# A change to a kernel

A Trainium2 kernel in Tile. Each change is traced through the code before it is run; then its result is given, and at the end why.

## The inputs

From the reference program:

~~~python
D_MODEL = 2048
BATCH = 1
SEQ = 512
DEPTH = 1
ATT_HEADS = 16
ATT_KV_HEADS = 2
HEAD_DIM = 64
ATT_WIDTH = ATT_HEADS * HEAD_DIM
KV_WIDTH = ATT_KV_HEADS * HEAD_DIM
GROUP = ATT_HEADS // ATT_KV_HEADS
WINDOW = 128
BLOCK = 128
ROT_DIM = HEAD_DIM // 4
ROPE_THETA = 500000.0
HG_HEADS = 8
HG_EXPAND = 128
HG_HEAD_V = 128
HG_F_WIDTH = HG_HEADS * HG_EXPAND
HG_V_WIDTH = HG_HEADS * HG_HEAD_V
CHUNK = 64
N_LB = DEPTH + 1
FFN_HIDDEN = ((8 * D_MODEL // 3 + 255) // 256) * 256
N_MOD = 6
IN_COLS = ATT_WIDTH + 2 * KV_WIDTH + 2 * HG_F_WIDTH + 2 * HG_V_WIDTH + 2 * D_MODEL
EPS = 1e-6
kernel_name = "hybrid_swa_sink_hgrn2_gated_block"
_drawn_inputs = setup_inputs
def setup_inputs(seed: int = 0) -> dict:
    key = jax.random.key(seed)
    ks = jax.random.split(key, 20)
    f32 = jnp.float32
    nrm = lambda k, shape, scale: (jax.random.normal(k, shape, f32) * scale)
    gain = lambda k, shape: 1.0 + 0.05 * jax.random.normal(k, shape, f32)
    offsets = jax.random.randint(ks[2], (BATCH, 1), 0, 4096, dtype=jnp.int32)
    positions = (offsets + jnp.arange(SEQ, dtype=jnp.int32)[None, :]).astype(jnp.int32)
    return {
        "x": nrm(ks[0], (BATCH, SEQ, D_MODEL), 1.0),
        "c": nrm(ks[1], (BATCH, D_MODEL), 1.0),
        "positions": positions,
        "w_ada": nrm(ks[3], (DEPTH, D_MODEL, N_MOD * D_MODEL), 0.5 * D_MODEL ** -0.5),
        "b_ada": nrm(ks[4], (DEPTH, N_MOD * D_MODEL), 0.02),
        "g_pre_mix": gain(ks[5], (DEPTH, D_MODEL)),
        "g_post_mix": gain(ks[6], (DEPTH, D_MODEL)),
        "g_pre_ffn": gain(ks[7], (DEPTH, D_MODEL)),
        "g_post_ffn": gain(ks[8], (DEPTH, D_MODEL)),
        "w_in": nrm(ks[9], (DEPTH, D_MODEL, IN_COLS), D_MODEL ** -0.5),
        "attn_sinks": nrm(ks[10], (DEPTH, ATT_HEADS), 1.0),
        "w_attn_proj": nrm(ks[11], (DEPTH, ATT_WIDTH, D_MODEL), ATT_WIDTH ** -0.5),
        "hg_lower_bounds": nrm(ks[12], (N_LB, HG_F_WIDTH), 0.5),
        "hg_norm": gain(ks[13], (DEPTH, HG_HEAD_V)),
        "w_hgrn_proj": nrm(ks[14], (DEPTH, HG_V_WIDTH, D_MODEL), HG_V_WIDTH ** -0.5),
        "w_out": nrm(ks[15], (DEPTH, D_MODEL, D_MODEL), D_MODEL ** -0.5),
        "w_ffn_in": nrm(ks[16], (DEPTH, D_MODEL, 2 * FFN_HIDDEN), D_MODEL ** -0.5),
        "w_ffn_out": nrm(ks[17], (DEPTH, FFN_HIDDEN, D_MODEL), FFN_HIDDEN ** -0.5),
    }
def setup_inputs(seed=0):
    import zlib
    import numpy as np
    out = dict(_drawn_inputs(seed))
    spreads = {}
    factors = {'g_post_ffn': 2.677, 'attn_sinks': 5.022, 'hg_lower_bounds': 4.117, 'hg_norm': 3.365}
    for name, (base, spread) in spreads.items():
        noise = np.random.default_rng([zlib.crc32(name.encode()), seed]).standard_normal(out[name].shape)
        drawn = base * np.exp(spread * noise) if base else spread * noise
        out[name] = __import__('jax').numpy.asarray(drawn.astype(out[name].dtype))
    for name, factor in factors.items():
        out[name] = (out[name] * factor).astype(out[name].dtype)
    return out
~~~

## The kernel

This version passes the check below. Parts that the changes do not touch are left out, as marked.

~~~python
import math
from contextlib import ExitStack
import concourse.bass as bass
import concourse.tile as tile
from concourse import mybir
from concourse._compat import with_exitstack
F32 = mybir.dt.float32
F32R = mybir.dt.float32r
I32 = mybir.dt.int32
AF = mybir.ActivationFunctionType
ALU = mybir.AluOpType
AX = mybir.AxisListType
P = 128
S = 512
NTB = S // P
D = 2048
KC = D // P
HID = 5632
HC = HID // P
HG = 8
EPS = 1e-6
LEVELS = (32, 16, 8, 4, 2, 1, 64)
GRP = 4
NGRP = HC // GRP
DVE_KC = 4
MAGIC = 12582912.0
TWO_PI = 2.0 * math.pi
C1 = 6.28125
C2 = 0.0019350051879882812
C3 = TWO_PI - C1 - C2
PI_DOWN = 3.1415925
FIRST = {"ident": P, "ones": P, "c": KC, "gpre": 2 * KC, "bada": 2 * KC}
REST = {"amask": 256, "hmask": 6 * 32, "sink": 16, "lb": 2 * HG, "hgain": 1, "invf": 8}
class _Background:
    def __init__(self):
        self.waiting, self.live, self.now, self.width = [], [], 0, 2
    def add(self, chain):
        task = [chain, 0]
        self.waiting.append(task)
        return task
    def _step(self, task):
        try:
            task[1] = self.now + (next(task[0]) or 1)
        except StopIteration:
            self.live.remove(task)
            task[0] = None
    def tick(self):
        self.now += 1
        while self.waiting and len(self.live) < self.width:
            task = self.waiting.pop(0)
            task[1] = self.now
            self.live.append(task)
        for task in self.live:
            if task[1] <= self.now:
                self._step(task)
                return
    def finish(self, tasks=None):
        while (self.live or self.waiting) if tasks is None else any(t[0] is not None for t in tasks):
            self.tick()
@with_exitstack
def kernel_body(
    ctx: ExitStack,
    tc: tile.TileContext,
    x: bass.AP,
    first_c: bass.AP,
    rest_c: bass.AP,
    pos: bass.AP,
    ada_r: bass.AP,
    ada_l: bass.AP,
    bada_l: bass.AP,
    g_post: bass.AP,
    w_qa: bass.AP,
    w_kv: bass.AP,
    w_ih: bass.AP,
    w_hg: bass.AP,
    w_gate: bass.AP,
    w_ap: bass.AP,
    w_hp: bass.AP,
    w_out: bass.AP,
    w_fi: bass.AP,
    w_fo: bass.AP,
    out: bass.AP,
):
    nc = tc.nc
    bg = _Background()
    ctx.enter_context(tc.manual_schedule(engines={mybir.EngineType.PE}))
    PSUM = bass.MemoryType.PSUM
    const = ctx.enter_context(tc.tile_pool(name="const", bufs=1))
    actx = ExitStack()
    actp = actx.enter_context(tc.tile_pool(name="actp", bufs=1))
    staging = ExitStack()
    stage = staging.enter_context(tc.tile_pool(name="stage", bufs=3))
    dram = ctx.enter_context(tc.tile_pool(name="dram", bufs=1, space=bass.MemoryType.DRAM))
    banks = ExitStack()
    psum = {
        "acc": banks.enter_context(tc.tile_pool(name="psa", bufs=5, space=PSUM)),
        "bg": banks.enter_context(tc.tile_pool(name="psb", bufs=3, space=PSUM)),
    }
    def acc_bank():
        return psum["acc"].tile([P, 512], F32, name="acc", tag="acc")
    def bg_bank():
        return psum["bg"].tile([P, 512], F32, name="bg", tag="bg" if psum["bg"] is not psum["acc"] else "acc")
    ahead = [20]
    def load_w(ap, width=1024):
        with tc.high_priority(offset=ahead[0]):
            raw = stage.tile([P, 1024], F32, name="wraw", tag="wraw")
            hi = stage.tile([P, 1024], F32R, name="whi", tag="whi")
            lo = stage.tile([P, 1024], F32R, name="wlo", tag="wlo")
            nc.sync.dma_start(raw[:, :width], ap)
            nc.scalar.copy(out=hi[:, :width], in_=raw[:, :width])
            nc.vector.tensor_tensor(
                out=lo[:, :width], in0=raw[:, :width], in1=hi[:, :width].bitcast(F32), op=ALU.subtract
            )
        return hi, lo
    def split(hi, lo, src):
        nc.scalar.copy(out=hi, in_=src)
        nc.vector.tensor_tensor(out=lo, in0=src, in1=hi.bitcast(F32), op=ALU.subtract)
    def mm3(pt, a, b, first, last):
        (ahi, alo), (bhi, blo) = a, b
        nc.tensor.matmul(pt, lhsT=ahi, rhs=bhi, start=first, stop=False)
        nc.tensor.matmul(pt, lhsT=ahi, rhs=blo, start=False, stop=False)
        nc.tensor.matmul(pt, lhsT=alo, rhs=bhi, start=False, stop=last)
    def tblock(wap, idx, xs, tok=slice(0, S)):
        pt = acc_bank()[:, tok]
        nk = len(xs)
        for half in range(nk // 8):
            whi, wlo = load_w(wap[idx * (nk // 8) + half])
            for j in range(8):
                k = half * 8 + j
                cs = slice(j * P, (j + 1) * P)
                mm3(pt, (whi[:, cs], wlo[:, cs]), (xs[k][0][:, tok], xs[k][1][:, tok]), k == 0, k == nk - 1)
                if j % 2:
                    bg.tick()
        return pt
    def nunit(wap, idx0, xs, evac, tbs=range(NTB)):
        pts = {tb: acc_bank() for tb in tbs}
        nk = len(xs)
        for t in range(nk // 2):
            whi, wlo = load_w(wap[idx0 + t])
            for tb in tbs:
                ts_ = slice(tb * P, (tb + 1) * P)
                for j in range(2):
                    k = 2 * t + j
                    cs = slice(j * 512, (j + 1) * 512)
                    mm3(pts[tb], (xs[k][0][:, ts_], xs[k][1][:, ts_]), (whi[:, cs], wlo[:, cs]),
                        k == 0, k == nk - 1)
                if t == nk // 2 - 1:
                    evac(tb, pts[tb])
                bg.tick()
    apair = [(actp.tile([P, 2, S], F32R, name=f"ahi{k}"), actp.tile([P, 2, S], F32R, name=f"alo{k}")) for k in range(KC // 2)]
    acts = [(apair[k // 2][0][:, k % 2], apair[k // 2][1][:, k % 2]) for k in range(KC)]
    right = ExitStack()
    vp = right.enter_context(tc.tile_pool(name="vp", bufs=1, side="right"))
    first = const.tile([P, sum(FIRST.values())], F32, name="first")
    rest = vp.tile([P, sum(REST.values())], F32, name="rest")
    pos_i = vp.tile([P, NTB], I32, name="pos_i")
# ... lines 157 to 170 left out
    ab = const.tile([P, 2, 2, KC], F32, name="ab")
    def rstd(ss, n, width, pool):
        r = pool.tile([P, width], F32, name="rstd", tag="rstd", bufs=2)
        nc.vector.tensor_scalar(out=r, in0=ss, scalar1=1.0 / n, scalar2=EPS, op0=ALU.mult, op1=ALU.add)
        nc.scalar.activation(out=r, in_=r, func=AF.Sqrt)
        nc.vector.reciprocal(out=r, in_=r)
        return r
    lb = const.tile([P, HG], F32, name="lb")
    oml = const.tile([P, HG], F32, name="oml")
    cos_t = const.tile([P, NTB, 8], F32, name="cos_t")
    sin_t = const.tile([P, NTB, 8], F32, name="sin_t")
    def prep_tables(pool):
        mx = pool.tile([P, HG], F32, name="lbm")
        e = pool.tile([P, 2, HG], F32, name="lbe")
        nc.vector.tensor_tensor(out=mx, in0=lbr[:, 0], in1=lbr[:, 1], op=ALU.max)
        for i in range(2):
            nc.vector.tensor_tensor(out=e[:, i], in0=lbr[:, i], in1=mx, op=ALU.subtract)
        nc.scalar.activation(out=e, in_=e, func=AF.Exp)
        nc.vector.tensor_tensor(out=mx, in0=e[:, 0], in1=e[:, 1], op=ALU.add)
        nc.vector.reciprocal(out=mx, in_=mx)
        nc.vector.tensor_tensor(out=lb, in0=e[:, 0], in1=mx, op=ALU.mult)
        nc.vector.tensor_scalar(out=oml, in0=lb, scalar1=-1.0, scalar2=1.0, op0=ALU.mult, op1=ALU.add)
        pf = pool.tile([P, NTB], F32, name="posf")
        ang = pool.tile([P, NTB, 8], F32, name="ang")
        n = pool.tile([P, NTB, 8], F32, name="angn")
        nc.vector.tensor_copy(pf, pos_i)
        for tb in range(NTB):
            nc.vector.tensor_scalar(out=ang[:, tb], in0=invf, scalar1=pf[:, tb:tb + 1], scalar2=None, op0=ALU.mult)
        for m in (4096.0, 1.0):
            nc.vector.tensor_scalar(out=n, in0=ang, scalar1=1.0 / (m * TWO_PI), scalar2=MAGIC,
                                    op0=ALU.mult, op1=ALU.add)
            nc.vector.tensor_scalar(out=n, in0=n, scalar1=MAGIC, scalar2=None, op0=ALU.subtract)
            for cc in (C1, C2, C3):
                nc.vector.scalar_tensor_tensor(out=ang, in0=n, scalar=-m * cc, in1=ang,
                                               op0=ALU.mult, op1=ALU.add)
        nc.vector.tensor_scalar(out=ang, in0=ang, scalar1=PI_DOWN, scalar2=-PI_DOWN, op0=ALU.min, op1=ALU.max)
        nc.scalar.activation(out=sin_t, in_=ang, func=AF.Sin)
        nc.scalar.activation(out=n, in_=ang, func=AF.Sin, scale=0.5)
        nc.vector.tensor_tensor(out=n, in0=n, in1=n, op=ALU.mult)
        nc.vector.tensor_scalar(out=cos_t, in0=n, scalar1=-2.0, scalar2=1.0, op0=ALU.mult, op1=ALU.add)
    def ada_acc(pool, tiles, kcs, width, bias_row, bufs):
        acc = pool.tile([P, 512], F32, name="adaacc", tag="adaacc", bufs=2)
        nc.vector.memset(acc[:, :width], 0.0)
        nc.gpsimd.dma_start(acc[0:1, :width], bias_row)
        kc = 0
        for ap in tiles:
            t = pool.tile([P, 2048], F32, name="ada", tag="ada", bufs=bufs)
            nc.sync.dma_start(t, ap)
            for j in range(kcs):
                nc.vector.scalar_tensor_tensor(
                    out=acc[:, :width], in0=t[:, j * width:(j + 1) * width], scalar=c_sb[:, kc:kc + 1],
                    in1=acc[:, :width], op0=ALU.mult, op1=ALU.add)
                kc += 1
        return acc
    hT = acts
    q0_banks = [acc_bank() for _ in range(NTB)]
    v_half = [vp.tile([P, NTB, 512], F32, name=f"v{i}") for i in range(2)]
    left = ExitStack()
    kvp = left.enter_context(tc.tile_pool(name="kvp", bufs=1))
    kv = [kvp.tile([P, 512], F32, name=f"kv{i}") for i in range(2)]
    with tc.tile_pool(name="ramp", bufs=1, reuse_waits="tile") as rp:
        xt = rp.tile([P, NTB, D], F32, name="xt")
        ss = rp.tile([P, NTB], F32, name="ss")
        for tb in range(NTB):
            nc.sync.dma_start(xt[:, tb], x[tb * P:(tb + 1) * P])
        nc.sync.dma_start(rest, rest_c)
        nc.sync.dma_start(pos_i, pos)
        c_pad = rp.tile([P, KC, 32], F32, name="c_pad")
        nc.vector.memset(c_pad, 0.0)
        nc.vector.tensor_copy(c_pad[:, :, 0], c_sb)
        nc.vector.tensor_scalar(out=bada1[:, 0], in0=bada1[:, 0], scalar1=1.0, scalar2=None, op0=ALU.add)
        for tb in range(NTB):
            nc.scalar.activation(out=v_half[1].rearrange("p n v -> p (n v)"), in_=xt[:, tb], func=AF.Square, accum_out=ss[:, tb:tb + 1])
            r = rstd(ss[:, tb:tb + 1], D, 1, rp)
            nc.vector.tensor_scalar(out=xt[:, tb], in0=xt[:, tb], scalar1=r, scalar2=None, op0=ALU.mult)
        weights = {}
        def ada_block(k):
            pm = bg_bank()
            part = rp.tile([P, 256], F32, name="part", tag="part", bufs=2)
            for t in range(2):
                wt = rp.tile([P, 2048], F32, name="ada", tag="ada", bufs=4)
                nc.sync.dma_start(wt, ada_r[2 * k + t])
                for j in range(8):
                    kc, g = 8 * t + j, j % 4
                    w = wt[:, j * 256:(j + 1) * 256]
                    if kc == 0:
                        nc.vector.tensor_scalar(out=part, in0=w, scalar1=c_sb[:, 0:1], scalar2=None, op0=ALU.mult)
                    elif kc < DVE_KC:
                        nc.vector.scalar_tensor_tensor(out=part, in0=w, scalar=c_sb[:, kc:kc + 1], in1=part,
                                                       op0=ALU.mult, op1=ALU.add)
                    else:
                        nc.tensor.matmul(pm[32 * g:32 * g + 32, 0:256], lhsT=c_pad[:, kc], rhs=w,
                                         start=(kc < DVE_KC + 4), stop=(kc >= 12), tile_position=(0, 32 * g))
            nc.vector.tensor_tensor(out=part, in0=part, in1=pm[:, 0:256], op=ALU.add)
            return pm, part
        def make_h(k, pm, part):
            for i in range(2):
                nc.tensor.matmul(pm[:, 256 + i:257 + i], lhsT=part[:, i * P:(i + 1) * P], rhs=ones[:, 0:1], start=True, stop=True)
            pt = bg_bank()
            for tb in range(NTB):
                nc.tensor.transpose(pt[:, tb * P:(tb + 1) * P], xt[:, tb, k * P:(k + 1) * P], ident)
            nc.vector.tensor_scalar(out=ab[:, 0, 0, k:k + 1], in0=pm[:, 256:257], scalar1=bada1[:, 0, k:k + 1],
                                    scalar2=gpre[:, 0, k:k + 1], op0=ALU.add, op1=ALU.mult)
            nc.vector.tensor_tensor(out=ab[:, 0, 1, k:k + 1], in0=pm[:, 257:258], in1=bada1[:, 1, k:k + 1], op=ALU.add)
            h = rp.tile([P, S], F32, name="h", tag="h", bufs=2)
            nc.scalar.activation(out=h, in_=pt, func=AF.Identity, scale=ab[:, 0, 0, k:k + 1], bias=ab[:, 0, 1, k:k + 1])
            split(acts[k][0], acts[k][1], h)
        def q_part(k):
            if k % 2 == 0:
                weights["q"] = load_w(w_qa[k // 2])
            qhi, qlo = weights["q"]
            cs = slice((k % 2) * 512, (k % 2) * 512 + 512)
            for tb in range(NTB):
                ts_ = slice(tb * P, (tb + 1) * P)
                mm3(q0_banks[tb], (acts[k][0][:, ts_], acts[k][1][:, ts_]), (qhi[:, cs], qlo[:, cs]), k == 0, k == KC - 1)
        def v_part(k):
            vhi, vlo = load_w(w_ih[k // 2])
            for tb in range(NTB):
                ts_ = slice(tb * P, (tb + 1) * P)
                pv = acc_bank() if tb % 2 == 0 else bg_bank()
                for j in range(2):
                    xh = acts[k - 1 + j]
                    cs = slice(j * 512, j * 512 + 512)
                    mm3(pv, (xh[0][:, ts_], xh[1][:, ts_]), (vhi[:, cs], vlo[:, cs]), j == 0, j == 1)
                dst = v_half[0][:, tb]
                if k == 1:
                    nc.vector.tensor_copy(dst, pv)
                else:
                    nc.vector.tensor_tensor(out=dst, in0=dst, in1=pv, op=ALU.add)
        def kv_part(t):
            whi, wlo = load_w(w_kv[t])
            for half in range(2):
                pk = acc_bank() if half == 0 else bg_bank()
                for i in range(2):
                    tb = 2 * half + i
                    ts_ = slice(tb * P, (tb + 1) * P)
                    for j in range(4):
                        xh = acts[4 * t + j]
                        cs = slice(j * 256, j * 256 + 256)
                        mm3(pk[:, i * 256:i * 256 + 256], (xh[0][:, ts_], xh[1][:, ts_]), (whi[:, cs], wlo[:, cs]),
                            i == 0 and j == 0, i == 1 and j == 3)
                if t == 0:
                    nc.vector.tensor_copy(kv[half], pk)
                else:
                    nc.vector.tensor_tensor(out=kv[half], in0=kv[half], in1=pk, op=ALU.add)
        for k in range(KC + 1):
            if k < KC:
                pm, part = ada_block(k)
            if k > 0:
                q_part(k - 1)
            if k < KC:
                make_h(k, pm, part)
            if k > 0 and k % 2 == 0:
                v_part(k - 1)
            if k > 0 and k % 4 == 0:
                kv_part(k // 4 - 1)
            if k == 4:
                prep_tables(rp)
    ahead[0] = 120
    o_dram = dram.tile([HG, P, S], F32, name="o_dram")
    hp = right.enter_context(tc.tile_pool(name="hgw", bufs=1, side="right"))
    def project(hd):
        pq = tblock(w_hg, hd * 3, hT)
        q = hp.tile([P, S], F32, name="q", tag="q", bufs=4)
        nc.scalar.activation(out=q, in_=pq, func=AF.Sigmoid)
        nc.vector.tensor_tensor(out=q, in0=q, in1=pq, op=ALU.mult)
        pf = tblock(w_hg, hd * 3 + 1, hT)
        f = hp.tile([P, S], F32, name="f", tag="f")
        nc.scalar.activation(out=f, in_=pf, func=AF.Sigmoid)
        nc.vector.tensor_scalar(out=f, in0=f, scalar1=oml[:, hd:hd + 1], scalar2=lb[:, hd:hd + 1],
                                op0=ALU.mult, op1=ALU.add)
        key = hp.tile([P, S], F32, name="key", tag="key", bufs=4)
        nc.vector.tensor_scalar(out=key, in0=f, scalar1=-1.0, scalar2=1.0, op0=ALU.mult, op1=ALU.add)
        nc.scalar.activation(out=f, in_=f, func=AF.Ln)
        b = hp.tile([P, S], F32, name="b", tag="b", bufs=4)
        for tb in range(NTB):
            ts_ = slice(tb * P, (tb + 1) * P)
            nc.vector.tensor_tensor_scan(out=b[:, ts_], data0=ones, data1=f[:, ts_], initial=0.0, op0=ALU.mult, op1=ALU.add)
        return q, key, b
    gates = {}
    def project_g(hd):
        pg = tblock(w_hg, hd * 3 + 2, hT)
        gates[hd] = hp.tile([P, S], F32, name="sg", tag="sg", bufs=3)
        nc.scalar.activation(out=gates[hd], in_=pg, func=AF.Sigmoid)
    def recur(hd, q, key, b):
        bc = b.rearrange("p (n t) -> p n t", t=P)
        vh = v_half[hd // 4][:, :, (hd % 4) * P:(hd % 4 + 1) * P]
        kd = xp.tile([P, 3, P], F32, name="kd", tag="kd", bufs=2)
        nc.vector.tensor_tensor(out=kd, in0=bc[:, 0:3, P - 1:P].broadcast_to([P, 3, P]), in1=bc[:, 0:3], op=ALU.subtract)
        nc.scalar.activation(out=kd, in_=kd, func=AF.Exp)
        nc.vector.tensor_tensor(out=kd, in0=kd, in1=key.rearrange("p (n t) -> p n t", t=P)[:, 0:3], op=ALU.mult)
        qe = xp.tile([P, S], F32, name="qe", tag="qe", bufs=2)
        nc.scalar.activation(out=qe, in_=b, func=AF.Exp)
        ebl = xp.tile([P, NTB], F32, name="ebl", tag="ebl", bufs=2)
        nc.vector.tensor_copy(ebl, qe.rearrange("p (n t) -> p n t", t=P)[:, :, P - 1])
        nc.vector.tensor_tensor(out=qe, in0=qe, in1=q, op=ALU.mult)
        X = xp.tile([P, 7, S], F32, name="X", tag="X", bufs=2)
        for li, m in enumerate(LEVELS):
            bv = b.rearrange("p (n a m) -> p n a m", a=2, m=m)
            xv = X[:, li].rearrange("p (n a m) -> p n a m", a=2, m=m)
            nb = S // (2 * m)
            ref = bv[:, :, 0, m - 1:m].broadcast_to([P, nb, m])
            nc.vector.tensor_tensor(out=xv[:, :, 0], in0=ref, in1=bv[:, :, 0], op=ALU.subtract)
            nc.vector.tensor_tensor(out=xv[:, :, 1], in0=bv[:, :, 1], in1=ref, op=ALU.subtract)
        nc.scalar.activation(out=X, in_=X, func=AF.Exp)
        yield 7 if hd else 10
        pk = bg_bank()
        for tb in range(3):
            nc.tensor.transpose(pk[:, tb * P:(tb + 1) * P], kd[:, tb], ident)
        kdn = xp.tile([P, 3, P], F32, name="kdn", tag="kdn", bufs=2)
        nc.scalar.copy(out=kdn, in_=pk[:, 0:384].rearrange("p (n t) -> p n t", t=P))
        for li, m in enumerate(LEVELS):
            xv = X[:, li].rearrange("p (n a m) -> p n a m", a=2, m=m)
            nc.vector.tensor_tensor(out=xv[:, :, 0], in0=xv[:, :, 0],
                                    in1=key.rearrange("p (n a m) -> p n a m", a=2, m=m)[:, :, 0], op=ALU.mult)
            nc.vector.tensor_tensor(out=xv[:, :, 1], in0=xv[:, :, 1],
                                    in1=q.rearrange("p (n a m) -> p n a m", a=2, m=m)[:, :, 1], op=ALU.mult)
        yield 3
        pu = bg_bank()
        for tb in range(3):
            nc.tensor.matmul(pu[:, tb * P:(tb + 1) * P], lhsT=kdn[:, tb], rhs=vh[:, tb], start=True, stop=True)
        st = xp.tile([P, 3, P], F32, name="st", tag="st", bufs=2)
        nc.scalar.copy(out=st[:, 0], in_=pu[:, 0:P])
        for tb in (1, 2):
            nc.vector.scalar_tensor_tensor(out=st[:, tb], in0=st[:, tb - 1], scalar=ebl[:, tb:tb + 1],
                                           in1=pu[:, tb * P:(tb + 1) * P], op0=ALU.mult, op1=ALU.add)
        yield 5
        sct = scT[hd % 2]
        for tb in range(NTB):
            t0 = tb * P
            pb = bg_bank()
            psv = pb[:, 0:192].rearrange("p (l t) -> p l t", t=32)
            for li in range(6):
                for a in range(4):
                    sub = slice(t0 + 32 * a, t0 + 32 * a + 32)
                    lhs, rhs = (X[:, li + 1, sub], X[:, li + 1, sub]) if li < 5 else (key[:, sub], q[:, sub])
                    nc.tensor.matmul(psv[32 * a:32 * a + 32, li], lhsT=lhs, rhs=rhs, start=True, stop=True,
                                     tile_position=(0, 32 * a))
            for a in (0, 2):
                nc.tensor.matmul(pb[32 * a:32 * a + 32, 192:224], lhsT=X[:, 0, t0 + 32 * a:t0 + 32 * a + 32],
                                 rhs=X[:, 0, t0 + 32 * a + 32:t0 + 32 * a + 64], start=True, stop=True, tile_position=(0, 32 * a))
            nc.tensor.matmul(pb[0:64, 256:320], lhsT=X[:, 6, t0:t0 + 64], rhs=X[:, 6, t0 + 64:t0 + P], start=True, stop=True)
            pm = xp.tile([P, 6, 32], F32, name="pm", tag="tmp", bufs=2)
            nc.vector.tensor_tensor(out=pm, in0=psv, in1=hmask, op=ALU.mult)
            for a in range(4):
                rows = slice(32 * a, 32 * a + 32)
                nc.vector.tensor_reduce(out=sct[rows, tb, 32 * a:32 * a + 32], in_=pm[rows].rearrange("p l t -> p t l"),
                                        axis=AX.X, op=ALU.add)
# ... lines 419 to 425 left out
        ss = xp.tile([P, NTB], F32, name="hss", tag="hss", bufs=2)
        on = xp.tile([P, NTB, P], F32, name="hon", tag="hon", bufs=2)
# ... lines 428 to 439 left out
        oT = xp.tile([P, S], F32, name="oT", tag="tmp", bufs=2)
# ... lines 441 to 443 left out
    a_dram = dram.tile([8, P, S], F32, name="a_dram")
    def rope(pool, t, tb, nh):
        cs = cos_t[:, tb].unsqueeze(1).broadcast_to([P, nh, 8])
        sn = sin_t[:, tb].unsqueeze(1).broadcast_to([P, nh, 8])
        tmp = pool.tile([P, 4, 8, 8], F32, name="ropet", tag="ropet", bufs=1)
        t1, t2 = t[:, :, 0:8], t[:, :, 8:16]
        nc.vector.tensor_tensor(out=tmp[:, 0, :nh], in0=t1, in1=cs, op=ALU.mult)
        nc.vector.tensor_tensor(out=tmp[:, 1, :nh], in0=t2, in1=sn, op=ALU.mult)
        nc.vector.tensor_tensor(out=tmp[:, 2, :nh], in0=t2, in1=cs, op=ALU.mult)
        nc.vector.tensor_tensor(out=tmp[:, 3, :nh], in0=t1, in1=sn, op=ALU.mult)
        nc.vector.tensor_tensor(out=t1, in0=tmp[:, 0, :nh], in1=tmp[:, 1, :nh], op=ALU.subtract)
        nc.vector.tensor_tensor(out=t2, in0=tmp[:, 2, :nh], in1=tmp[:, 3, :nh], op=ALU.add)
    with tc.tile_pool(name="attw", bufs=1, reuse_waits="tile") as ap_:
        kT = ap_.tile([P, 4, S], F32R, name="kT")
        def prep_k(tb):
            src = kv[tb // 2][:, (tb % 2) * 256:(tb % 2) * 256 + 256]
            kn = ap_.tile([P, 2, 64], F32, name="kn", tag="kn", bufs=2)
            nc.scalar.copy(out=kn, in_=src[:, 0:P].rearrange("p (g d) -> p g d", g=2))
            rope(ap_, kn, tb, 2)
            ks = ap_.tile([P, 2, 2, 2, 64], F32R, name="ks", tag="qT", bufs=3)
# ... lines 464 to 468 left out
            for i in range(2):
                for g in range(2):
                    sl = slice((2 * i + g) * P, (2 * i + g + 1) * P)
                    nc.tensor.transpose(pt[:, sl], ks[:, i, g].bitcast(F32).rearrange("p a d -> p (a d)"), ident)
            nc.scalar.copy(out=kT[:, :, tb * P:(tb + 1) * P], in_=pt.rearrange("p (j t) -> p j t", j=4))
        def evac_q(tb, pt):
            qn = ap_.tile([P, 8, 64], F32, name="qn", tag="qn", bufs=4)
            nc.scalar.mul(qn, pt.rearrange("p (h d) -> p h d", h=8), 0.125)
            rope(ap_, qn, tb, 8)
            return qn
        def attend4(g, tb, half, qn):
            h0 = g * 8 + half * 4
            qs = ap_.tile([P, 4, 2, 64], F32R, name="qs", tag="qs", bufs=3)
            split(qs[:, :, 0], qs[:, :, 1], qn[:, half * 4:half * 4 + 4])
            yield 3
            qT = ap_.tile([P, 4, P], F32R, name="qT", tag="qT", bufs=3)
# ... lines 485 to 490 left out
            sb = ap_.tile([P, 4, 256], F32, name="sc", tag="sc", bufs=3)
            m, negm, den, es = (ap_.tile([P, 4], F32, name=nm, tag=nm, bufs=3) for nm in ("m", "negm", "den", "es"))
# ... lines 493 to 517 left out
            for kb in range(k0 // P, 2):
# ... lines 519 to 521 left out
                pT = ap_.tile([P, 512], F32, name="pT", tag="pT", bufs=3)
# ... lines 523 to 531 left out
            at = ap_.tile([P, 2, P], F32, name="at", tag="at", bufs=1)
            nc.scalar.copy(out=at, in_=po[:, 0:256].rearrange("p (j t) -> p j t", j=2))
            nc.gpsimd.dma_start(a_dram[h0 // 2:h0 // 2 + 2, :, tb * P:(tb + 1) * P].rearrange("j p t -> p j t"), at)
        def attend(g, tb, qn):
            return [bg.add(attend4(g, tb, half, qn)) for half in range(2)]
# ... lines 537 to 543 left out
        def ev_q(tb, pt):
            bg.finish(tasks[tb])
            late.extend(attend(1, tb, evac_q(tb, pt)))
# ... lines 547 to 554 left out
    with tc.tile_pool(name="xp", bufs=1, side="right", reuse_waits="tile") as xp:
        scT = [xp.tile([P, NTB, P], F32, name=f"scT{i}") for i in range(2)]
# ... lines 557 to 559 left out
        def ev_v(tb, pt):
            nc.scalar.copy(out=v_half[1][:, tb], in_=pt)
        nunit(w_ih, 8, hT, ev_v)
        for hd in range(4, HG):
            bg.finish(tasks[hd - 4:hd - 3])
# ... lines 565 to 575 left out
    x1_dram = dram.tile([S, D], F32, name="x1_dram")
    G1p = ExitStack()
    G1 = G1p.enter_context(tc.tile_pool(name="g1", bufs=1, reuse_waits="tile")).tile([P, D], F32, name="G1")
    g2_dram = dram.tile([P, D], F32, name="g2_dram")
    with tc.tile_pool(name="mrg", bufs=1, reuse_waits="tile") as mp:
        def reload(src):
            pairs = []
            with tc.high_priority(offset=200):
                for i in range(0, 8, 2):
                    raw = stage.tile([P, 1024], F32, name="wraw", tag="wraw")
                    nc.sync.dma_start(raw.rearrange("p (a t) -> p a t", a=2), src[i:i + 2].rearrange("a p t -> p a t"))
                    for a in range(2):
                        hh = (mp.tile([P, S], F32R, name=f"bhi{i + a}", tag=f"bhi{i + a}"),
                              mp.tile([P, S], F32R, name=f"blo{i + a}", tag=f"blo{i + a}"))
                        split(hh[0], hh[1], raw[:, a * S:(a + 1) * S])
                        pairs.append(hh)
            return pairs
        def late_ada(pool, i, post):
# ... lines 594 to 596 left out
            if i < 8:
                for j in range(4):
                    nc.tensor.matmul(pm[:, j:j + 1], lhsT=acc[:, j * P:(j + 1) * P], rhs=ones[:, 0:1], start=True, stop=True)
                if i < 4:
                    ks = slice(4 * i, 4 * i + 4)
                    nc.vector.scalar_tensor_tensor(out=ab[:, 1, 0, ks], in0=pm[:, 0:4], scalar=1.0,
                                                   in1=gpre[:, 1, ks], op0=ALU.add, op1=ALU.mult)
                else:
                    ks = slice(4 * i - 16, 4 * i - 12)
                    nc.vector.tensor_copy(ab[:, 1, 1, ks], pm[:, 0:4])
            else:
                nc.tensor.matmul(pm, lhsT=ones, rhs=acc, start=True, stop=True)
                sl = slice((i % 4) * 512, (i % 4) * 512 + 512)
                dst = post[:, sl]
                if i >= 12:
                    dst = pool.tile([P, 512], F32, name="g2p", tag="g2p", bufs=2)
# ... lines 613 to 621 left out
        m1 = [mp.tile([P, S], F32, name=f"m1_{i}") for i in range(KC)]
        def gate(pg):
            sg = mp.tile([P, S], F32, name="sgm", tag="sgm", bufs=6)
            nc.scalar.activation(out=sg, in_=pg, func=AF.Sigmoid)
            return sg
# ... lines 627 to 629 left out
        sgs.append(gate(tblock(w_gate, 5, hT)))
        for dc in range(KC):
            py = tblock(w_ap, dc, attn)
            nc.vector.tensor_tensor(out=m1[dc], in0=sgs.pop(0), in1=py, op=ALU.mult)
            if dc % 3 != 2:
                bg.add(late_ada(mp, next(pieces), G1))
            if dc + 6 < KC + 4:
                sgs.append(gate(tblock(w_gate, dc + 6, hT)))
        sgs.append(gate(tblock(w_gate, KC + 4, hT)))
        om = reload(o_dram)
        for dc in range(KC):
            if 5 <= dc + 4 < KC:
                sgs.append(gate(tblock(w_gate, KC + dc + 4, hT)))
            py = tblock(w_hp, dc, om)
            sg = sgs.pop(0)
            nc.vector.tensor_tensor(out=sg, in0=sg, in1=py, op=ALU.mult)
            nc.vector.tensor_tensor(out=m1[dc], in0=m1[dc], in1=sg, op=ALU.add)
            if dc % 2 == 0 and dc < 10:
                bg.add(late_ada(mp, next(pieces), G1))
        bg.finish()
        for k in range(KC):
            split(acts[k][0], acts[k][1], m1[k])
    f_dram = dram.tile([7, NGRP, P, 1024], F32, name="f_dram")
    fftx, hidx, rightB, leftA = ExitStack(), ExitStack(), ExitStack(), ExitStack()
    fft = []
    ccp = hidx.enter_context(tc.tile_pool(name="ccp", bufs=1, side="right", reuse_waits="tile"))
    nb = rightB.enter_context(tc.tile_pool(name="nrmb", bufs=1, side="right", reuse_waits="tile"))
    na = leftA.enter_context(tc.tile_pool(name="nrma", bufs=1, reuse_waits="tile"))
    y1 = [nb.tile([P, 2, D], F32, name=f"y1_{half}") for half in range(2)]
    ssq = nb.tile([P, 2, NTB, 4], F32, name="ssq")
    ss = nb.tile([P, 2, NTB], F32, name="ssn")
    junk = [na.tile([P, 512], F32, name=f"junk{i}") for i in range(2)]
    xrs = [na.tile([P, D], F32, name=f"xr{i}") for i in range(2)]
    G1b = na.tile([P, D], F32, name="G1b")
    nc.gpsimd.dma_start(G1b, G1)
    def norm1(tb):
# ... lines 666 to 669 left out
        for n in range(2):
            sl = slice(n * 1024, (n + 1) * 1024)
            nc.vector.scalar_tensor_tensor(out=xr[:, sl], in0=yt[:, sl], scalar=r, in1=xr[:, sl], op0=ALU.mult, op1=ALU.add)
            nc.scalar.activation(out=yt[:, sl], in_=xr[:, sl], func=AF.Square, accum_out=ssq[:, 1, tb, n:n + 1])
# ... lines 674 to 677 left out
    def rows(half, c):
        return y1[half][:, :, 2 * c * P:(2 * c + 2) * P].rearrange("p i (k t) -> p k i t", k=2)
    def turn(half, c):
        pt = bg_bank().rearrange("p (k i t) -> p k i t", k=2, i=2)
        for kk in range(2):
            k = 2 * c + kk
            for i in range(2):
                nc.tensor.transpose(pt[:, kk, i], y1[half][:, i, k * P:(k + 1) * P], ident)
        for kk in range(2):
            k = 2 * c + kk
            nc.scalar.activation(out=rows(half, c)[:, kk], in_=pt[:, kk], func=AF.Identity, scale=ab[:, 1, 0, k:k + 1],
                                 bias=ab[:, 1, 1, k:k + 1])
    def places(pair, half):
        return [t[:, :, half * 256:half * 256 + 256].rearrange("p k (i t) -> p k i t", i=2) for t in pair]
    def to_h2_first(wait):
        yield wait
        for c in range(8):
            turn(0, c)
            split(*places(apair[c], 0), rows(0, c))
            yield 2
    def to_h2_second(wait):
        yield wait
        def fplace(c, a):
            return [t[:, a].rearrange("p k (i t) -> p k i t", i=2) for t in fx[c]]
# ... lines 702 to 725 left out
    def form(i, kp):
        if i in (1, 5):
            src, sl = acts[kp], slice(0, 256) if i == 1 else slice(256, 512)
        elif i in (2, 4):
            src, sl = acts[kp + 8], slice(0, 256) if i == 2 else slice(256, 512)
        else:
            a = {6: 0, 7: 1, 3: 2}[i]
            return fx[kp // 2][0][:, a, kp % 2], fx[kp // 2][1][:, a, kp % 2]
        return src[0][:, sl], src[1][:, sl]
    for half in range(2):
        tbs = (2 * half, 2 * half + 1)
        for n in range(4):
            def ev(tb, pt, n=n):
                sl = slice(n * 512, (n + 1) * 512)
                nc.scalar.activation(out=junk[tb % 2], in_=pt, func=AF.Square, accum_out=ssq[:, 0, tb, n:n + 1])
                nc.vector.tensor_tensor(out=y1[tb // 2][:, tb % 2, sl], in0=G1b[:, sl], in1=pt, op=ALU.mult)
            nunit(w_out, n * 8, acts, ev, tbs)
        if half == 1:
            bg.finish()
# ... lines 745 to 753 left out
    psum["acc"] = banks.enter_context(tc.tile_pool(name="psu", bufs=6, space=PSUM, reuse_waits="tile"))
    psum["bg"] = banks.enter_context(tc.tile_pool(name="psv", bufs=2, space=PSUM, reuse_waits="tile"))
    upx = ExitStack()
    ffs = upx.enter_context(tc.tile_pool(name="ffs", bufs=1, reuse_waits="tile"))
    ffx = upx.enter_context(tc.tile_pool(name="ffx", bufs=1, reuse_waits="tile"))
    fx = [(ffx.tile([P, 3, 2, 256], F32R, name=f"fxh{c}"), ffx.tile([P, 3, 2, 256], F32R, name=f"fxl{c}")) for c in range(4)]
    ffw = upx.enter_context(tc.tile_pool(name="ffw", bufs=1, reuse_waits="tile"))
    bg.add(to_h2_second(5))
    def wtile(pool, ap, tag, bufs):
        t = pool.tile([P, 1024], F32, name=tag, tag=tag, bufs=bufs)
        nc.sync.dma_start(t, ap)
        return t
    def wsplit(pool, src):
        hi = pool.tile([P, 1024], F32R, name="bhi", tag="bhi", bufs=3)
        lo = pool.tile([P, 1024], F32R, name="blo", tag="blo", bufs=3)
        split(hi, lo, src)
        return hi, lo
    def sub(out, a, b):
        nc.vector.tensor_tensor(out=out, in0=a, in1=b, op=ALU.subtract)
    def weight_form(i, c, load, kept, keep):
        def plus(out, a, b):
            nc.vector.tensor_tensor(out=out, in0=a, in1=b, op=ALU.add)
# ... lines 776 to 804 left out
    def joined_form(i, c, load, quad, kept):
        def join(t, kh, nh):
            nc.gpsimd.dma_start(t, quad(kh, nh, c), accum_op=ALU.add)
            return t
        with tc.high_priority(offset=80):
            if i in (5, 6, 4):
                if c not in kept:
                    kept[c] = load(0, 0, c, "t")
                return join(kept[c], *{5: (0, 1), 6: (1, 1), 4: (1, 0)}[i])
            t = load(*{3: (1, 1), 7: (0, 1)}[i], c, "b")
            return join(t, 1, 1) if i == 7 else t
    def mm_unit(bank, a, b, kk, first, last):
        cs = slice(kk * 512, (kk + 1) * 512)
        for tb in range(2):
            ts_ = slice(tb * P, (tb + 1) * P)
            (ahi, alo), (bhi, blo) = a, b
            kw = dict(skip_group_check=True)
            nc.tensor.matmul(bank[tb], lhsT=ahi[:, ts_], rhs=bhi[:, cs], start=first, stop=False, **kw)
            nc.tensor.matmul(bank[tb], lhsT=ahi[:, ts_], rhs=blo[:, cs], start=False, stop=False, **kw)
            nc.tensor.matmul(bank[tb], lhsT=alo[:, ts_], rhs=bhi[:, cs], start=False, stop=last, **kw)
    def up_product(j, i, st, keep=True):
        last = j == NGRP - 1
# ... lines 827 to 830 left out
        def quad(kh, nh, c):
            return w_fi[((j * 2 + kh) * 2 + nh) * 4 + c]
        def load(kh, nh, c, tag):
            return wtile(ffs, quad(kh, nh, c), "bq", 10)
        for c in range(4):
            with tc.high_priority(offset=ahead[0]):
                if j < 2 and i not in (1, 2):
                    b = wsplit(ffw, joined_form(i, c, load, quad, st["kept"]))
                else:
                    b = wsplit(ffw, weight_form(i, c, load, st["kept"], keep))
            for kk in range(2):
                mm_unit(bank, form(i, 2 * c + kk), b, kk, bool(fresh) and c == 0 and kk == 0, c == 3 and kk == 1)
                bg.tick()
        def copy(sign=1.0):
            t = ccp.tile([P, 2, 512], F32, name="cc", tag="cc", bufs=2) if i in (1, 4) else fft[0].tile([P, 2, 512], F32, name="cd", tag="cd", bufs=2)
            for tb in range(2):
                if sign < 0:
                    nc.scalar.mul(t[:, tb], bank[tb], sign)
                else:
                    nc.scalar.copy(out=t[:, tb], in_=bank[tb])
            return t
        def add(t, op=ALU.add):
            for tb in range(2):
                nc.vector.tensor_tensor(out=t[:, tb], in0=t[:, tb], in1=bank[tb], op=op)
# ... lines 855 to 862 left out
        elif i == 2:
            add(st["c11"])
            nc.scalar.activation(out=st["c11"], in_=st["c11"], func=AF.Silu)
        elif i == 4 and last:
            st["c21"] = copy()
        elif i == 7:
            add(st["c22"])
        if i == (7 if last else 4):
# ... lines 871 to 874 left out
            else:
                sg = fft[0].tile([P, 2, 512], F32, name="cd", tag="cd", bufs=2)
# ... lines 877 to 881 left out
        st["done"].add(i)
        if i in (2, 3) and {2, 3} <= st["done"]:
            nc.vector.tensor_tensor(out=st["c11"], in0=st["c11"], in1=st["c12"], op=ALU.mult)
            bg.add(hid_turn(st, 0, st["c11"]) if j < NGRP - 1 else hid_last(j, st))
    def hid_turn(st, half, hid):
        yield 6
        ht = fft[0].tile([P, 4, 256], F32, name=f"ht{half}", tag=f"ht{half}")
        st["ht", half] = ht
        for b in range(2):
            pt = bg_bank().rearrange("p (a t) -> p a t", a=2)
            for a in range(2):
                for tb in range(2):
                    nc.tensor.transpose(pt[:, a, tb * P:(tb + 1) * P], hid[:, tb, (2 * b + a) * P:(2 * b + a + 1) * P], ident)
            nc.scalar.copy(out=ht[:, 2 * b:2 * b + 2], in_=pt)
            yield 1
    def hid_forms(j, st):
# ... lines 898 to 900 left out
        def tmp():
            return fft[0].tile([P, 2, 256], F32, name="sraw", tag="sraw", bufs=3)
        def put(i, src):
            fs = fft[0].tile([P, 2, 2, 256], F32R, name="fs", tag="fs", bufs=2)
            split(fs[:, 0], fs[:, 1], src)
            nc.gpsimd.dma_start(f_dram[i - 1, j], fs.bitcast(F32).rearrange("p h m t -> p (h m t)"))
# ... lines 907 to 923 left out
    def hid_last(j, st):
        yield from hid_turn(st, 0, st["c11"])
        yield from hid_forms(j, st)
    def group():
        return {"kept": {}, "done": set()}
# ... lines 929 to 934 left out
    fft.append(fftx.enter_context(tc.tile_pool(name="fft", bufs=1, side="right", reuse_waits="tile")))
    for j in range(NGRP):
        st = sts.get(j) or group()
        for i in (5, 6, 3, 7, 4) if j < 2 else (1, 5, 6, 3, 7, 2, 4) if j < NGRP - 1 else (1, 2, 5, 6, 4, 7, 3):
            up_product(j, i, st, keep=not (i == 2 and j == NGRP - 1))
    upx.close()
    actx.close()
    banks.close()
    banks = ExitStack()
    psum["acc"] = psum["bg"] = banks.enter_context(tc.tile_pool(name="psd", bufs=8, space=PSUM, reuse_waits="tile"))
    dnx, drx = ExitStack(), ExitStack()
    dlw = dnx.enter_context(tc.tile_pool(name="dlw", bufs=1, reuse_waits="tile"))
    dlf = dnx.enter_context(tc.tile_pool(name="dlf", bufs=1, reuse_waits="tile"))
    dlt = dnx.enter_context(tc.tile_pool(name="dlt", bufs=1, reuse_waits="tile"))
    def quarter(half, nh, cg, tb):
        return y2[2 * half + tb][:, nh * 1024 + cg * 512:nh * 1024 + cg * 512 + 512]
    where = {"c11": (0, 0), "c12": (0, 1), "c21": (1, 0), "c22": (1, 1)}
    put_to = {1: "c11", 2: "c11", 6: "c12", 3: "c12", 5: "c22", 7: "c22", 4: "c21"}
    def finish_part(tb, col, lo, hi):
        yt, sl = y2[tb], slice(lo, hi)
        jk = dr.tile([P, 1024], F32, name="jk", tag="jk", bufs=1)
        nc.scalar.activation(out=jk[:, :hi - lo], in_=yt[:, sl], func=AF.Square, accum_out=ss3[:, tb, col:col + 1])
        nc.vector.tensor_tensor(out=yt[:, sl], in0=yt[:, sl], in1=G2[:, sl], op=ALU.mult)
    def finish_rows(tb):
        ts_ = slice(tb * P, (tb + 1) * P)
        ssum = dr.tile([P, 1], F32, name="ssum", tag="ssum", bufs=2)
        nc.vector.tensor_reduce(out=ssum, in_=ss3[:, tb], axis=AX.X, op=ALU.add)
        r = rstd(ssum, D, 1, dr)
        for n in range(4):
            sl = slice(n * 512, (n + 1) * 512)
            nc.vector.scalar_tensor_tensor(out=y2[tb][:, sl], in0=y2[tb][:, sl], scalar=r, in1=xr2[tb % 2][:, sl], op0=ALU.mult, op1=ALU.add)
            if n % 2:
                sl = slice(n * 512 - 512, (n + 1) * 512)
                nc.sync.dma_start(out[ts_, sl], y2[tb][:, sl])
    def residual(tb):
        nc.gpsimd.dma_start(xr2[tb % 2], x1_dram[tb * P:(tb + 1) * P])
    def later(i):
        yield 4
        for tb in range(2):
            if i == 1:
                finish_part(tb, 0, 0, 1024)
            elif i == 3:
                finish_part(tb, 1, 1024, 2048)
                finish_rows(tb)
                residual(2 + tb)
            else:
                finish_part(2 + tb, 0, 1024, 2048)
            yield 2
    for part, js in enumerate((range(0, 6), range(6, NGRP))):
        kept, bank = {}, {}
        for i in ((1, 5, 6, 3, 7, 2, 4) if part == 0 else (2, 1, 5, 6, 3, 7, 4)):
            end = part == 1 and i == 4
            chain = {1: "x", 6: "x", 7: "x", 4: "x" if part == 0 else "w", 5: "y", 3: "y", 2: "z"}[i]
            fresh = chain not in bank
# ... lines 989 to 991 left out
            def quad(kh, nh, c):
                return w_fo[((c[1] * 2 + kh) * 2 + nh) * NGRP + c[0]]
            def load(kh, nh, c, tag):
                return wtile(dlt if tag == "t" else dlq, quad(kh, nh, c), "tq" if tag == "t" else "bq",
                             12 if tag == "t" else 15)
            def evict(cg, tb):
                dst, src = quarter(*where[put_to[i]], cg, tb), bank[chain][cg][tb]
                if part == 0 and i == 5:
                    nc.scalar.mul(dst, src, -1.0)
                elif part == 0 and i in (1, 6, 4):
                    nc.scalar.copy(out=dst, in_=src)
                else:
                    nc.vector.tensor_tensor(out=dst, in0=dst, in1=src, op=ALU.subtract if i in (5, 3) else ALU.add)
                if part == 1 and i == 7:
                    dst = quarter(1, 0, cg, tb)
                    nc.vector.tensor_tensor(out=dst, in0=dst, in1=src, op=ALU.add)
            for j, cg in [(j, cg) for cg in range(2) for j in js] if end else [(j, cg) for j in js for cg in range(2)]:
                with tc.high_priority(offset=ahead[0]):
                    if j not in fas:
                        fas[j] = dlf.tile([P, 2, 2, 256], F32R, name="fa", tag="fa", bufs=6)
                        nc.gpsimd.dma_start(fas[j].bitcast(F32).rearrange("p h m t -> p (h m t)"), f_dram[i - 1, j])
                    b = wsplit(dlw, weight_form(i, (j, cg), load, kept, i != 2 or part == 0))
                for kk in range(2):
                    mm_unit(bank[chain][cg], (fas[j][:, 0, kk], fas[j][:, 1, kk]), b, kk, fresh and j == js[0] and kk == 0,
                            j == js[-1] and kk == 1)
                    bg.tick()
                if end and j == js[-1]:
                    for tb in range(2):
                        evict(cg, tb)
# ... lines 1021 to 1023 left out
            if part == 0 and i == 1:
# ... lines 1025 to 1027 left out
                dlq = dnx.enter_context(tc.tile_pool(name="dlq", bufs=1, reuse_waits="tile"))
                dr = drx.enter_context(tc.tile_pool(name="dr", bufs=1, side="right", reuse_waits="tile"))
                y2 = [dr.tile([P, D], F32, name=f"y2_{tb}") for tb in range(NTB)]
                G2 = dr.tile([P, D], F32, name="G2")
                xr2 = [dr.tile([P, D], F32, name=f"xr2_{tb}") for tb in range(2)]
                ss3 = dr.tile([P, NTB, 3], F32, name="ss3")
# ... lines 1034 to 1037 left out
            if not end:
                for tb in range(2):
                    for cg in range(2):
                        evict(cg, tb)
                if part == 1 and i in (1, 3, 7):
                    bg.add(later(i))
    bg.finish()
# ... lines 1045 to 1047 left out
def _t_pack(w):
    k, n = w.shape
    return w.reshape(k // 1024, 8, P, n // P, P).transpose(3, 0, 2, 1, 4).reshape(-1, P, 1024)
def _n_pack(w):
    k, n = w.shape
    return w.reshape(k // 256, 2, P, n // 512, 512).transpose(3, 0, 2, 1, 4).reshape(-1, P, 1024)
def _layout(x, c, positions, w_ada, b_ada, g_pre_mix, g_post_mix, g_pre_ffn, g_post_ffn, w_in, attn_sinks,
# ... lines 1055 to 1060 left out
    bshift1, bscale1, bgate1, bshift2, bscale2, bgate2 = np.split(ba, 6)
    sr = np.concatenate([scale1.reshape(KC, P, KC, P), shift1.reshape(KC, P, KC, P)], axis=3)
    ada_r = sr.reshape(2, 8, P, KC, 256).transpose(3, 0, 2, 1, 4).reshape(2 * KC, P, 2048)
    late = np.concatenate([scale2, shift2, gate1, gate2], axis=1)
    ada_l = late.reshape(4, 4, P, 16, 512).transpose(3, 0, 2, 1, 4).reshape(64, P, 2048)
    bada_l = np.concatenate([bscale2, bshift2, bgate1, bgate2]).reshape(16, 512)
    def cols(v, n):
        return np.asarray(v).reshape(n, P).T
# ... lines 1069 to 1077 left out
    parts = {
        "ident": np.eye(P, dtype=np.float32),
        "ones": np.ones((P, P), np.float32),
        "c": cols(np.asarray(c)[0], KC),
        "gpre": np.concatenate([cols(g_pre_mix, KC), cols(g_pre_ffn, KC)], axis=1),
        "bada": np.concatenate([cols(bscale1, KC), cols(bshift1, KC)], axis=1),
        "amask": amask,
        "hmask": hmask.reshape(P, -1),
# ... lines 1086 to 1090 left out
    return {
# ... lines 1092 to 1101 left out
        "w_kv": np.concatenate([ka, va], axis=1).reshape(4, 4, P, 256).transpose(0, 2, 1, 3).reshape(4, P, 1024),
        "w_ih": _n_pack(ih),
        "w_hg": _t_pack(hg),
        "w_gate": _t_pack(np.concatenate([ga, gth], axis=1)),
# ... lines 1106 to 1111 left out
def kernel(**inputs):
# ... lines 1113 to 1117 left out
    for name, a in _layout(**inputs).items():
        a = np.ascontiguousarray(a)
        arrays[f"in_{name}_dram"] = a
        args.append(nc.dram_tensor(f"in_{name}_dram", a.shape, mybir.dt.from_np(a.dtype), kind="ExternalInput").ap())
    args.append(nc.dram_tensor("out_0_dram", (S, D), F32, kind="ExternalOutput").ap())
# ... lines 1123 to 1127 left out
~~~

## The check

Each version is built for the chip and then run in the instruction-level simulator with its race detector on. The run must end, and the outputs must be finite and agree with the reference within bounds. A version can fail by a data race, a semaphore race, a deadlock, NaN or inf, wrong values, a read of memory that it has not written, or a refusal by the build. The simulator fills memory that was never written with NaN and refuses most reads of bytes that still belong to an earlier tile. Tile gives a tile its slot at its first write; tiles of one tag take their slots in the order in which the code first writes them, while other ready work may be reordered; a deadlock over slots is found when the kernel is built. The race detector takes semaphore waits and drains, with what follows from them, as order. Queue order serves between TensorE's matmuls and transposes, except in the row-tile case below; on another engine it does not order a compute instruction's write after an earlier compute instruction's read, whatever the distance. It also counts as data races, when nothing orders them, two engines on one PSUM bank and 32-partition quadrant, reads included; two matmuls from different row tiles of one tiling mode into one bank and quadrant; and two Pool instructions in which different Q7 cores both read or both write the same 16 partitions, the cores being counted from each operand's start partition. A wait on an engine's compute instruction covers its earlier compute instructions. Most reads of SBUF or PSUM bytes last written under another tensor's name are refused, padding included.

## Change 1, to the kernel above

~~~diff
--- before.py
+++ after.py
@@ -22,7 +22,7 @@
 LEVELS = (32, 16, 8, 4, 2, 1, 64)
 GRP = 4
 NGRP = HC // GRP
-DVE_KC = 4
+DVE_KC = 8
 MAGIC = 12582912.0
 TWO_PI = 2.0 * math.pi
 C1 = 6.28125
@@ -284,16 +284,16 @@
                 ts_ = slice(tb * P, (tb + 1) * P)
                 mm3(q0_banks[tb], (acts[k][0][:, ts_], acts[k][1][:, ts_]), (qhi[:, cs], qlo[:, cs]), k == 0, k == KC - 1)
         def v_part(k):
-            vhi, vlo = load_w(w_ih[k // 2])
+            w = [load_w(w_ih[k // 2 - 1 + i]) for i in range(2)]
             for tb in range(NTB):
                 ts_ = slice(tb * P, (tb + 1) * P)
                 pv = acc_bank() if tb % 2 == 0 else bg_bank()
-                for j in range(2):
-                    xh = acts[k - 1 + j]
-                    cs = slice(j * 512, j * 512 + 512)
-                    mm3(pv, (xh[0][:, ts_], xh[1][:, ts_]), (vhi[:, cs], vlo[:, cs]), j == 0, j == 1)
+                for j in range(4):
+                    xh = acts[k - 3 + j]
+                    cs = slice((j % 2) * 512, (j % 2) * 512 + 512)
+                    mm3(pv, (xh[0][:, ts_], xh[1][:, ts_]), (w[j // 2][0][:, cs], w[j // 2][1][:, cs]), j == 0, j == 3)
                 dst = v_half[0][:, tb]
-                if k == 1:
+                if k == 3:
                     nc.vector.tensor_copy(dst, pv)
                 else:
                     nc.vector.tensor_tensor(out=dst, in0=dst, in1=pv, op=ALU.add)
@@ -320,10 +320,12 @@
                 q_part(k - 1)
             if k < KC:
                 make_h(k, pm, part)
-            if k > 0 and k % 2 == 0:
+            if k > 0 and k % 4 == 0:
                 v_part(k - 1)
-            if k > 0 and k % 4 == 0:
-                kv_part(k // 4 - 1)
+            if k > 4 and k % 4 == 2:
+                kv_part((k - 6) // 4)
+            if k == KC:
+                kv_part(3)
             if k == 4:
                 prep_tables(rp)
     ahead[0] = 120
~~~

### Trace

1. The diff in order.
 - `DVE_KC` 4 → 8: moves the split in `ada_block` between VectorE (`part`, tile `wt`) and TensorE (`pm`, bg bank), and changes the `start` expression.
 - `v_part`: two `load_w` calls instead of one (tags wraw, whi, wlo, 3 slots each), four k-blocks per bank, indices `k // 2 - 1 + i`, `acts[k - 3 + j]`, `w[j // 2]`, flags `j == 0`, `j == 3`, first-call test `k == 3`.
 - Main loop: `v_part` at `k % 4 == 0`; `kv_part((k - 6) // 4)` at k = 6, 10, 14; `kv_part(3)` at k == KC.

2. `ada_block`, `kc = 8 * t + j`. For t=0, kc runs 0..7. kc 0 takes `nc.vector.tensor_scalar(out=part, in0=w, scalar1=c_sb[:, 0:1]...)`, and kc 1..7 take the `scalar_tensor_tensor` with `in1=part`. For t=1, kc runs 8..15, all matmuls. Does each quadrant still open its group? `start=(kc < DVE_KC + 4)` is kc < 12. kc 8, 9, 10, 11 have g = 0, 1, 2, 3 and start; kc 12..15 have g = 0..3, do not start, and have `stop=(kc >= 12)`. Each quadrant gets one start and one accumulating stop. The Trainium skill's PSUM page says that `first_mm` clears the bits of the bank in the quadrants written, so four quadrants of one bank stay independent. All 16 kc are counted once. A constant of 12 or more would have left start wrong or the pm empty; 8 does not.

3. Is all of pm[:, 0:256] written before `in1=pm[:, 0:256]`? The outputs are 32 partitions at 32g, g = 0..3, 256 columns: complete. c_pad is `[P, KC, 32]`, zeroed whole, with column 0 filled; slices 8..15 are valid, and 4..7 are merely unread. Three of four column groups differ only in column tile, not row tile (`(0, 32 * g)`), so no row-tile conflict arises. The VectorE operands w and part are SBUF tiles with start partition 0, and the scalar is a [P,1] column of c_sb, the same form as kc 1..3 used.

4. Tile lifetimes: `wt` has tag ada with 4 slots. The t=0 tile was read by VectorE and TensorE; now only VectorE reads it (j 0..7). Can the DMA for block k+2 overwrite it early? Its release depends on its actual accessors, now the eight VectorE reads; the t=1 tile is released by its eight matmuls. The PE wait removed for t=0 protected only PE reads, which are gone. `part` has 2 slots; block k+2's first write reuses block k's slot after make_h(k)'s matmuls, a release that counts those reads. The in-place chain is a tracked read-after-write.

5. `make_h` writes pm columns 256 and 257 with start=True. Could this wipe the groups at 0:256? Its lhsT is part, and part is final only after the VectorE add has read pm, so the accumulation is over. Bits are cleared, not data.

6. `v_part` arguments are k-1 = 3, 7, 11, 15. Weight indices: 3 → 0, 1; 7 → 2, 3; 11 → 4, 5; 15 → 6, 7. The old calls with 1, 3, ..., 15 gave 0..7, so the set is the same. acts: 3 → 0..3; 7 → 4..7; 15 → 12..15. `_n_pack` puts two 128-row blocks in each tile, block b at columns 512b, so tile t holds k-blocks 2t and 2t+1. For k=7: j=0 is acts[4] with tile 2 columns 0:512, j=1 acts[5] with tile 2 columns 512:1024, j=2 acts[6] with tile 3 columns 0:512, j=3 acts[7] with tile 3's second half. `cs` by `j % 2` and `w[j // 2]` match at every j.

7. Flags: `mm3(... j == 0, j == 3)` starts only at the very first of 12 matmuls and stops on the last. First call k=3 does `tensor_copy(dst, pv)`, so v_half[0] tb 0..3 is written before any add. The calls at 7, 11 and 15 add. v_half[0] is not the Square scratch; that is v_half[1].

8. Are acts ready? At loop k=4, make_h(4) has been emitted, so acts[0..4] exist; v_part(3) reads 0..3. At k=16, make_h(15) ran at k=15; v_part(15) reads up to acts[15]. No unwritten read.

9. Slots of whi/wlo, three each, in code order of first writes: q0 (k=1) slot A, q2 (k=3) B, v0 C and v1 A (k=4), q4 (k=5) B, kv0 (k=6) C, q6 (k=7), v2 and v3 (k=8). Does holding two v tiles at once together with a q pair deadlock? `weights["q"]` is loaded at even q_part index and last used at the next odd one. At k=4, q_part(3) is ahead of v_part(3) in the fixed TensorE order, so q2 is done with when v starts. v1 needs q0's slot, freed by q_part(1) at k=2. q4 needs q2's slot, freed by q_part(3). No pending load needs a tile whose last reader comes later in TensorE order than the load's own user. At most two are needed together, and the third can run ahead.

10. The same question at the end: q14 is loaded in q_part(14) at k=15 and last used in q_part(15) at k=16; then v6, v7 and kv3. kv3 takes q14's slot, whose readers precede v_part(15). This holds too. wraw slots are released by the ScalarE copy and the VectorE subtract; for slots, those wait only for earlier whi/wlo readers.

11. PSUM: acc has 5 slots and q0_banks hold 4, so pv for tb 0 and 2 share the last. tb 2's first matmul waits for tb 0's VectorE evacuation. That needs only the stopped group and dst. bg has 3: at k=4, pm(4) and pt(4) are released by make_h's VectorE and ScalarE reads, and pv for tb 1, 3 cycle through. No bg bank needs a later TensorE instruction to be released, except pm(k), whose part add and make_h(k) are before the next pm. Group length grows but the number of live banks does not. Two engines meet on one bank only through the tracked dependency.

12. `kv_part`: k=6 → 0, k=10 → 1, k=14 → 2, k=16 → 3. k=2 is excluded by `k > 4`; k=16 has 16 % 4 = 0, so it is not doubled. t=0 comes first and copies; t = 1, 2, 3 add. acts[4t..4t+3]: t=0 at k=6 reads 0..3, t=2 at k=14 reads 8..11, t=3 at k=16 reads 12..15. Each is written, and w_kv has 4 tiles. kv is first consumed by prep_k, emitted after the ramp block ends; its last adds are tracked accesses. Part of prep_k is left out, but its printed read is of kv itself.

13. Does anything rely on kv_part at k=4? `prep_tables(rp)` reads lbr, invf and pos_i only. No new tile shape or tag appears in SBUF, so space is unchanged. Summation order changes only in fp32; VectorE computes in fp32, so the numerical difference is rounding.

14. Weighing: every index set, start flag and first-copy test comes out complete. The riskiest new access is the pair of v weight tiles held together in three slots beside the q pair. It is closed by q_part(k - 1) standing before v_part(k - 1) in the manual TensorE order. The next is the start flag, closed by `kc < DVE_KC + 4` following the constant. The forecast is a pass.

Verdict before the run: it passes the check (chance of passing: 93 in 100).

### Result

The version passed the check. It also gave the right result on a Trainium2 chip.

## Why change 1 passed

A near version read memory that it had not written, or went out of bounds:

~~~text
RuntimeError: Attempt to read data for sbuf tensor ahi3_80 (id: 12) accessed memory that's uninitialized
~~~

From that version to this one:

~~~diff
--- before.py
+++ after.py
@@ -323,6 +323,8 @@
             if k > 0 and k % 4 == 0:
                 v_part(k - 1)
-            if k > 2 and k % 4 == 2 or k == KC:
-                kv_part((k - 2) // 4 if k < KC else 3)
+            if k > 4 and k % 4 == 2:
+                kv_part((k - 6) // 4)
+            if k == KC:
+                kv_part(3)
             if k == 4:
                 prep_tables(rp)
~~~

Each `kv_part(t)` reads `acts[4 * t + j]` for j = 0..3, so it must be emitted after `make_h(4t + 3)`. TensorE runs in written order, and Tile orders a read only behind writes already traced. A call placed too early therefore reads bytes that nothing has written.

The passing lines give `(k - 6) // 4` = 0, 1, 2 at k = 6, 10, 14, with highest reads `acts[3]`, `acts[7]` and `acts[11]`. The latest `make_h` has then made acts 6, 10 and 14. `kv_part(3)` runs at k = 16, after `make_h(15)`.

The near version used `(k - 2) // 4`, which gives t = 1 at k = 6, so the call reads `acts[4]` to `acts[7]`. `acts[7]` is the second half of `apair[3]`, the tile named `ahi3`, and is first written by `make_h(7)` in the next trip. The message names `ahi3`, which fits exactly. The same indexing never calls t = 0, so the `tensor_copy(kv[half], pk)` that opens `kv` would also be missing, and t = 3 would run twice. The run stopped before showing either.

`v_part(3)` at k = 4 reads acts 0 to 3, all made. The VectorE/TensorE split keeps one start per quadrant, at kc 8 to 11. The deciding rule comes from the code, and the message confirms it.

The trace in hindsight. The forecast was right. Step 12 decided it by listing k, t and the acts read; step 8 did the same for `v_part`. Step 2's aside "A constant of 12 or more would have left start wrong or the pm empty" is false at 12: kc 12..15 would each start and stop one quadrant, with `pm[:, 0:256]` complete; the first bad value is 13. Step 3's "Three of four column groups differ only in column tile" is false: all four do, at `(0, 32 * g)`. Neither touches the verdict. The run settles the doubts over three weight slots and the bank cycle in steps 9 to 11. Step 12 leaned partly on `prep_k`, which is partly left out. Step 14 ranked the weight slots riskiest, while the near version broke at the `kv_part` index.

To carry over. When a call that consumes blocks of a progressively produced array moves to another loop trip, list for each trip the highest block it reads against the last block already emitted, and check that the first index, which initialises the accumulator, is still called.
